# A change to a kernel

A Trainium2 kernel in Tile. Each change is traced through the code before it is run; then its result is given, and at the end why.

## The inputs

From the reference program:

~~~python
D_MODEL = 1024
BATCH = 1
SEQ = 512
DEPTH = 1
HEAD_DIM = 64
N_HEADS_DSA = 8
N_HEADS_MOBA = 8
N_IDX_HEADS = 4
IDX_DIM = 64
DSA_TOPK = 256
MOBA_BLOCK = 256
MOBA_TOPK = 3
N_BUCKETS = 32
MAX_DISTANCE = 128
D_FF = 2816
Q_BLOCK = 128
MOBA_Q_CHUNK = 32
EPS = 1e-6
W_DSA = N_HEADS_DSA * HEAD_DIM
W_MOBA = N_HEADS_MOBA * HEAD_DIM
W_IDX_Q = N_IDX_HEADS * IDX_DIM
SPLIT_SIZES = (W_DSA, W_DSA, W_DSA, W_MOBA, W_MOBA, W_MOBA, W_IDX_Q, IDX_DIM, N_IDX_HEADS, 2 * D_MODEL)
SPLIT_POINTS = tuple(int(v) for v in np.cumsum(SPLIT_SIZES)[:-1])
D_IN = int(sum(SPLIT_SIZES))
kernel_name = 'hybrid_dsa_moba_gated_macaron'
_drawn_inputs = setup_inputs
def setup_inputs(seed: int = 0) -> dict:
    key = jax.random.key(seed)
    ks = jax.random.split(key, 20)
    f32 = jnp.float32
    L = DEPTH
    def dense(k, shape):
        return jax.random.normal(k, shape, f32) * (shape[-2] ** -0.5)
    def gain(k, shape):
        return 1.0 + 0.02 * jax.random.normal(k, shape, f32)
    return {
        'x': jax.random.normal(ks[0], (BATCH, SEQ, D_MODEL), f32),
        'ffn1_norm': gain(ks[1], (L, D_MODEL)),
        'ffn1_w_gu': dense(ks[2], (L, D_MODEL, 2 * D_FF)),
        'ffn1_w_down': dense(ks[3], (L, D_FF, D_MODEL)),
        'mix_norm': gain(ks[4], (L, D_MODEL)),
        'w_in': dense(ks[5], (L, D_MODEL, D_IN)),
        'b_gate': 0.1 * jax.random.normal(ks[6], (L, 2 * D_MODEL), f32),
        'q_norm_dsa': gain(ks[7], (L, HEAD_DIM)),
        'k_norm_dsa': gain(ks[8], (L, HEAD_DIM)),
        'q_norm_moba': gain(ks[9], (L, HEAD_DIM)),
        'k_norm_moba': gain(ks[10], (L, HEAD_DIM)),
        'w_branch_dsa': dense(ks[11], (L, W_DSA, D_MODEL)),
        'w_branch_moba': dense(ks[12], (L, W_MOBA, D_MODEL)),
        'w_out': dense(ks[13], (L, D_MODEL, D_MODEL)),
        'ffn2_norm': gain(ks[14], (L, D_MODEL)),
        'ffn2_w_gu': dense(ks[15], (L, D_MODEL, 2 * D_FF)),
        'ffn2_w_down': dense(ks[16], (L, D_FF, D_MODEL)),
        'rel_bias': 0.1 * jax.random.normal(ks[17], (N_BUCKETS, N_HEADS_DSA + N_HEADS_MOBA), f32),
    }
def setup_inputs(seed=0):
    import zlib
    import numpy as np
    out = dict(_drawn_inputs(seed))
    spreads = {}
    factors = {'ffn1_norm': 4.873,
     'mix_norm': 5.413,
     'b_gate': 8.0,
     'q_norm_dsa': 8.0,
     'k_norm_dsa': 8.0,
     'q_norm_moba': 8.0,
     'k_norm_moba': 8.0,
     'ffn2_norm': 7.302,
     'rel_bias': 5.91}
    for name, (base, spread) in spreads.items():
        noise = np.random.default_rng([zlib.crc32(name.encode()), seed]).standard_normal(out[name].shape)
        drawn = base * np.exp(spread * noise) if base else spread * noise
        out[name] = __import__('jax').numpy.asarray(drawn.astype(out[name].dtype))
    for name, factor in factors.items():
        out[name] = (out[name] * factor).astype(out[name].dtype)
    return out
~~~

## The kernel

This version passes the check below.

~~~python
import math
from contextlib import ExitStack
import numpy as np
import concourse.bass as bass
import concourse.tile as tile
from concourse import mybir
from concourse._compat import with_exitstack
from concourse.masks import make_identity
F32 = mybir.dt.float32
F32R = mybir.dt.float32r
AF = mybir.ActivationFunctionType
ALU = mybir.AluOpType
P = 128
S = 512
D = 1024
F = 2816
DH = 64
NB = 32
TOPK = 128
EPS = 1e-6
BIG = 1e30
NQ = S // P
KD = D // P
C_QA, C_KA, C_VA, C_QB, C_KB, C_VB, C_QI, C_KI, C_G = 0, 512, 1024, 1536, 2048, 2560, 3072, 3328, 3396
NOSYNC = mybir.DependencyInfo(mybir.DependencyClass.NoSync, mybir.DependencyReason.DATA)
def f32(ap):
    return ap.bitcast(F32)
@with_exitstack
def block_kernel(ctx, tc, x, n1, wgu1, wd1, nmix, w_in, b_gate, qn_a, kn_a, qn_b, kn_b,
                 wb_a, wb_b, w_out, n2, wgu2, wd2, rel_bias, onehot, out):
    nc = tc.nc
    def pool(name, bufs=1, **kw):
        return ctx.enter_context(tc.tile_pool(name=name, bufs=bufs, **kw))
    cp = pool("const")
    sb = pool("sb")
    ps = pool("ps", space=bass.MemoryType.PSUM)
    dr = pool("dr", space=bass.MemoryType.DRAM)
    uid = [0]
    group = {"kind": None, "ops": [], "load": None}
    def table_op(kind, *a, **k):
        def after(prior, make):
            op = make()
            for x in prior:
                tc.add_manual_dep(op.ins, x.ins.name, NOSYNC, reason="table set")
            return op
        if group["kind"] != kind:
            prior, group["kind"], group["ops"], group["load"] = group["ops"][-16:], kind, [], None
            group["load"] = after(prior, lambda: nc.scalar.preload_act_table_set(kind))
        op = after([group["load"]], lambda: nc.scalar.activation(*a, **k))
        group["ops"].append(op)
        return op
    def sigmoid(*a, **k):
        table_op("sigmoid_and_others", *a, AF.Sigmoid, **k)
    def log_exp(out, src, fn, **k):
        table_op("natural_log_exp_and_others", out, src, fn, **k)
    ctx.enter_context(tc.manual_schedule(engines={mybir.EngineType.PE}))
    def T(tag, bufs, shape=(P, S), dt=F32, p=sb):
        uid[0] += 1
        return p.tile(list(shape), dt, tag=tag, name=f"{tag}{uid[0]}", bufs=bufs)
    def tmp(dt=F32):
        return T("tmp", 7, (P, S), dt)
    def lt():
        return T("lt", 4)
    def mmps():
        return T("mm", 3, p=ps)
    def sps():
        return T("s", 2, p=ps)
    def tps():
        return T("pt", 2, p=ps)
    def wunit(src, nk, c0, n, eng=nc.gpsimd):
        raw, hi, lo = (T(t, 3, (P, 1024), dt)[:, : nk * n].rearrange("p (k c) -> p k c", k=nk)
                       for t, dt in (("raw", F32), ("whi", F32R), ("wlo", F32R)))
        nc.sync.dma_start(raw, src[:, c0:c0 + n].rearrange("(k p) c -> p k c", p=P))
        nc.scalar.activation(hi, raw, AF.Copy)
        eng.tensor_sub(lo, raw, f32(hi))
        return hi, lo
    def mm3(pt, wh, wl, xh, xl, start, stop):
        nc.tensor.matmul(pt, wh, xh, start=start, stop=False)
        nc.tensor.matmul(pt, wh, xl, start=False, stop=False)
        nc.tensor.matmul(pt, wl, xh, start=False, stop=stop)
    def run(gen):
        for _ in gen:
            pass
    def together(gens, before=lambda k: None):
        for k, _ in enumerate(zip(*gens)):
            before(k)
        for g in gens:
            run(g)
    def mmk(pt, w, xs):
        wh, wl = w
        n = wh.shape[1]
        for k in range(n):
            mm3(pt, wh[:, k, :], wl[:, k, :], xs[k][0], xs[k][1], k == 0, k == n - 1)
            yield
    def split(tag, bufs, src, shape=(P, S)):
        hi = T(tag, bufs, shape, F32R)
        lo = T(tag, bufs, shape, F32R)
        nc.scalar.activation(hi, src, AF.Copy)
        nc.vector.tensor_sub(lo, src, f32(hi))
        return hi, lo
    ident = cp.tile([P, P], F32, name="ident")
    make_identity(nc, ident)
    onesd = cp.tile([P, P], F32, name="onesd")
    nc.gpsimd.memset(onesd, 1.0 / D)
    bd = cp.tile([P, P], F32R, name="bd")
    nc.gpsimd.memset(f32(bd), 0.0)
    nc.gpsimd.memset(f32(bd)[0:DH, 0:DH], 1.0 / DH)
    nc.gpsimd.memset(f32(bd)[DH:P, DH:P], 1.0 / DH)
    idle = lt()
    nc.vector.memset(idle, 0.0)
    warm = T("o", 1, p=ps)
    for _ in range(10):
        nc.tensor.matmul(warm[:, 0:S // 4], idle[:, 0:P], idle[:, 0:S // 4], start=True, stop=True)
    G_N1, G_MIX, G_N2, G_BG, G_QA, G_KA, G_QB, G_KB = 0, 8, 16, 24, 40, 41, 42, 43
    grow = cp.tile([8, P], F32, name="grow")
    nc.sync.dma_start(grow, n1[0].rearrange("(k p) -> k p", p=P))
    xn = []
    def load_x(c):
        xn.append(T("a", 16).rearrange("p (t c) -> p t c", t=NQ))
        nc.sync.dma_start(xn[c], x[:, c * P:(c + 1) * P].rearrange("(t p) c -> p t c", p=P))
    gT = cp.tile([P, 44], F32, name="gT")
    gp = tps()
    nc.tensor.transpose(gp[:, 0:8], grow, ident[0:8, 0:8])
    nc.vector.tensor_copy(gT[:, 0:8], gp[:, 0:8])
    epst = cp.tile([P, 1], F32, name="epst")
    nc.gpsimd.memset(epst, EPS)
    gqk = cp.tile([P, 4], F32, name="gqk")
    grow2 = cp.tile([36, P], F32, name="grow2")
    def load_gains():
        for r, a, n in ((G_MIX, nmix, 8), (G_N2, n2, 8), (G_BG, b_gate, 16)):
            nc.sync.dma_start(grow2[r - 8:r - 8 + n, :], a[0].rearrange("(k p) -> k p", p=P))
        for r, a in ((G_QA, qn_a), (G_KA, kn_a), (G_QB, qn_b), (G_KB, kn_b)):
            for e in range(2):
                nc.sync.dma_start(grow2[r - 8:r - 7, e * DH:(e + 1) * DH], a[0:1, :])
    def turn_gains():
        gp = tps()
        nc.tensor.transpose(gp[:, 0:36], grow2, ident[0:36, 0:36])
        nc.vector.tensor_copy(gT[:, 8:44], gp[:, 0:36])
        for i, f in enumerate((0.0625, -0.5, 0.0625, -0.5)):
            nc.vector.tensor_scalar(gqk[:, i:i + 1], gT[:, G_QA + i:G_QA + i + 1], f, None, op0=ALU.mult)
    def blocks(a):
        return a.rearrange("p (t c) -> p t c", c=P)
    def rev(a):
        o = a[:, P - 1:P]
        return bass.AP(o.tensor, o.offset, [list(o.ap[0]), [P, NQ], [-1, P]])
    def gcol(i):
        return gT[:, i:i + 1]
    h = [cp.tile([P, S], F32, name=f"h{c}") for c in range(KD)]
    def scaled(c, g0, src):
        xh = T("x", 16, (P, S), F32R)
        xl = T("x", 16, (P, S), F32R)
        g = gcol(g0 + c)
        nc.scalar.activation(xh, src, AF.Copy, scale=g)
        nc.vector.scalar_tensor_tensor(xl, src, g, f32(xh), op0=ALU.mult, op1=ALU.subtract)
        return xh, xl
    def squares(c, ssum):
        if c == 0:
            nc.scalar.activation(ssum, h[c], AF.Square)
        else:
            sq = tmp()
            nc.scalar.activation(sq, h[c], AF.Square)
            nc.vector.tensor_add(ssum, ssum, sq)
    def norm_tile(c, g0, ssum):
        x2 = scaled(c, g0, h[c])
        squares(c, ssum)
        return x2
    def rsqrt_parts(v):
        y, b = tmp(), tmp()
        log_exp(y, v, AF.Ln, bias=epst)
        log_exp(y, y, AF.Exp, scale=-0.5)
        nc.vector.scalar_tensor_tensor(b, v, EPS, y, op0=ALU.add, op1=ALU.mult)
        nc.vector.tensor_mul(b, b, y)
        return y, b
    def norm_r(ssum):
        p = tps()
        nc.tensor.matmul(p, onesd, ssum, start=True, stop=True)
        y, b = rsqrt_parts(p)
        r = T("R", 1)
        nc.vector.tensor_scalar(y, y, -0.5, None, op0=ALU.mult)
        nc.vector.scalar_tensor_tensor(r, b, -3.0, y, op0=ALU.add, op1=ALU.mult)
        return r
    PARTS = ((0, 8), (8, 8), (16, 6))
    def ffn(xs, norm, wgu, wd, after, eng, prep, before):
        tiles = []
        def start(f, eng=nc.gpsimd):
            if f < F // P:
                for pt, c0 in ((mmps(), f * P), (sps(), F + f * P)):
                    tiles.append((pt, mmk(pt, wunit(wgu, KD, c0, P, eng), xs)))
        start(0, eng)
        prep()
        together([t[1] for t in tiles], before)
        start(1)
        next(tiles[2][1])
        r = norm()
        for f0, nf in PARTS:
            acts = []
            for f in range(f0, f0 + nf):
                if f > 1:
                    start(f)
                if f in hooks:
                    hooks.pop(f)()
                (pg, gg), (pu, gu) = tiles.pop(0), tiles.pop(0)
                run(gg)
                run(gu)
                g1, s, u1 = tmp(), tmp(), tmp()
                nc.vector.tensor_mul(g1, pg, r)
                sigmoid(s, g1)
                nc.vector.tensor_mul(u1, pu, r)
                nc.vector.tensor_mul(g1, g1, s)
                nc.vector.tensor_mul(u1, g1, u1)
                acts.append(split("a", 16, u1))
            last = f0 + nf == F // P
            for c in range(KD):
                pd = mmps()
                run(mmk(pd, wunit(wd[f0 * P:(f0 + nf) * P], nf, c * P, P), acts))
                nc.vector.scalar_tensor_tensor(h[c], pd, 0.5, h[c], op0=ALU.mult, op1=ALU.add)
                if last:
                    after(c)
    xs1 = []
    ss1 = T("os", 1)
    def turn_x(c):
        if c < KD:
            p = tps()
            for t in range(NQ):
                nc.tensor.transpose(p[:, t * P:(t + 1) * P], xn[c][:, t, :], ident)
            xs1.append(scaled(c, G_N1, p))
            nc.scalar.activation(h[c], p, AF.Copy)
    load_x(0)
    def prep1():
        for c in range(1, KD):
            load_x(c)
        turn_x(0)
        turn_x(1)
    def norm1():
        for c in range(KD):
            squares(c, ss1)
        return norm_r(ss1)
    tab = cp.tile([NB + 1, 16], F32, name="tab")
    nc.gpsimd.memset(tab, BIG)
    fd = dr.tile([16, 640], F32, name="fd")
    ohs = []
    def load_tables():
        nc.sync.dma_start(tab[0:NB, :], rel_bias)
        for i in range(2):
            ohs.append(tmp()[0:NB + 1, 0:320])
            nc.sync.dma_start(ohs[i], onehot[:, i * 320:(i + 1) * 320])
        nc.scalar.activation(tab[0:NB, :], tab[0:NB, :], AF.Copy, scale=-1.0)
    def make_tables():
        for i in range(2):
            p = tps()
            nc.tensor.matmul(p[0:16, 0:320], tab, ohs[i], start=True, stop=True)
            frev = tmp()[0:16, 0:320]
            nc.vector.tensor_copy(frev, p[0:16, 0:320])
            nc.sync.dma_start(fd[:, i * 320:(i + 1) * 320], frev)
    hooks = {3: load_gains, 5: turn_gains, 8: load_tables, 10: make_tables}
    def bias_tile(hd):
        t = T("bias", 2)
        f0 = fd[hd:hd + 1, 0:S]
        nc.sync.dma_start(t, bass.AP(f0.tensor, f0.offset, [[1, P], [1, S]]))
        return t
    us = []
    ss2 = T("os", 1)
    ffn(xs1, norm1, wgu1, wd1, lambda c: us.append(norm_tile(c, G_MIX, ss2)), nc.vector, prep1, lambda k: turn_x(k + 2))
    steps = [0]
    late = []
    def later(n, fn):
        late.append((steps[0] + n, fn))
    def tick():
        steps[0] += 1
        for x in [x for x in late if x[0] <= steps[0]]:
            late.remove(x)
            x[1]()
    def flush():
        while late:
            late.pop(0)[1]()
    def unit(src, nk, c0, xs, post):
        p = mmps()
        for _ in mmk(p, wunit(src, nk, c0, P), xs):
            tick()
            yield
        post(p)
    def proj(c0, post):
        return unit(w_in, KD, c0, us, post)
    def ki_post(p):
        kx = tmp()
        nc.vector.tensor_mul(kx, p, r2)
        for e in range(2):
            nc.scalar.activation(ki[0][e * DH:(e + 1) * DH, :], kx[0:DH, :], AF.Copy)
        for e in range(2):
            nc.vector.tensor_sub(ki[1][e * DH:(e + 1) * DH, :], kx[0:DH, :], f32(ki[0])[0:DH, :])
        wx = tmp()
        nc.scalar.activation(blocks(wx)[DH:DH + 4], rev(kx)[DH:DH + 4], AF.Copy, scale=0.5)
        def tok():
            p = tps()
            for t in range(NQ):
                nc.tensor.transpose(p[:, t * 4:(t + 1) * 4], wx[DH:DH + 4, t * P:(t + 1) * P],
                                    ident[DH:DH + 4, DH:DH + 4])
            nc.vector.tensor_copy(wtok.rearrange("p t c -> p (t c)"), p[:, 0:16])
        later(9, tok)
    def qi_post(p):
        qx = tmp()
        nc.vector.tensor_mul(blocks(qx), rev(p), rev(r2))
        qi.append(split("a", 16, qx))
    def qk_post(p, gain, flip, dst):
        q1 = tmp()
        nc.vector.tensor_mul(q1, p, r2)
        sq = tmp()
        sh, sl = tmp(F32R), tmp(F32R)
        nc.scalar.activation(sh, q1, AF.Square)
        nc.gpsimd.tensor_mul(sq, q1, q1)
        nc.gpsimd.tensor_sub(sl, sq, f32(sh))
        def norm():
            p2 = mmps()
            nc.tensor.matmul(p2, bd, sh, start=True, stop=False)
            nc.tensor.matmul(p2, bd, sl, start=False, stop=True)
            y, b = rsqrt_parts(p2)
            nc.vector.scalar_tensor_tensor(b, b, -3.0, y, op0=ALU.add, op1=ALU.mult)
            if flip:
                nc.vector.tensor_mul(blocks(y), rev(q1), rev(b))
            else:
                nc.vector.tensor_mul(y, q1, b)
            hi, lo = T("qkv", 8, (P, S), F32R), T("qkv", 8, (P, S), F32R)
            nc.scalar.activation(hi, y, AF.Copy, scale=gain)
            nc.vector.scalar_tensor_tensor(lo, y, gain, f32(hi), op0=ALU.mult, op1=ALU.subtract)
            dst.extend([hi, lo])
        later(9, norm)
    def v_post(p, dst):
        vx = tmp()
        nc.vector.tensor_mul(vx, p, r2)
        def turn():
            pt = tps()
            for t in range(NQ):
                nc.tensor.transpose(pt[:, t * P:(t + 1) * P], vx[:, t * P:(t + 1) * P], ident)
            v = T("v", 2, (P, NQ, 2, 2, DH), F32R)
            src = pt.rearrange("p (t e d) -> p t e d", t=NQ, e=2)
            nc.scalar.activation(v[:, :, :, 0, :], src, AF.Copy)
            nc.vector.tensor_sub(v[:, :, :, 1, :], src, f32(v)[:, :, :, 0, :])
            dst.append(v.rearrange("p t e s d -> p t e (s d)"))
        later(6, turn)
    def qkv(br, pr):
        q, k, v = [], [], []
        c0 = (C_QA, C_QB)[br] + pr * P
        g = 2 * br
        return (q, k, v), [proj(c0, lambda p: qk_post(p, gqk[:, g:g + 1], True, q)),
                           proj(c0 + 512, lambda p: qk_post(p, gqk[:, g + 1:g + 2], False, k)),
                           proj(c0 + 1024, lambda p: v_post(p, v))]
    ki = [T("a", 16, (P, S), F32R) for _ in range(2)]
    qi = []
    wtok = cp.tile([P, NQ, 4], F32, name="wtok")
    WOFF = (0, 0, 256, 640)
    work = cp.tile([P, 1152], F32, name="work")
    def score(qt, hd):
        W = P * (qt + 1)
        acc = work[:, WOFF[qt]:WOFF[qt] + W]
        b = slice((hd % 2) * DH, (hd % 2) * DH + DH)
        qh, ql = (a[b, qt * P:(qt + 1) * P] for a in qi[hd // 2])
        p = sps()
        mm3(p[:, 0:W], qh, ql, ki[0][b, 0:W], ki[1][b, 0:W], True, True)
        rl = tmp()
        nc.scalar.activation(rl[:, 0:W], p[:, 0:W], AF.Relu, scale=0.125)
        wc = wtok[:, qt, hd:hd + 1]
        if hd == 0:
            nc.vector.tensor_scalar(acc, rl[:, 0:W], wc, None, op0=ALU.mult)
        else:
            nc.vector.scalar_tensor_tensor(acc, rl[:, 0:W], wc, acc, op0=ALU.mult, op1=ALU.add)
        if hd == 3:
            dg = acc[:, qt * P:W]
            nc.gpsimd.affine_select(out=dg, in_=dg, pattern=[[-1, P]], compare_op=ALU.is_ge, fill=-3e38,
                                    base=P - 1, channel_multiplier=-1)
    def topk(qt):
        W = P * (qt + 1)
        acc = work[:, WOFF[qt]:WOFF[qt] + W]
        for _ in range(TOPK // 8):
            m8 = T("m8", 4, (P, 8))
            nc.vector.max(out=m8, in_=acc)
            nc.vector.match_replace(out=acc, in_to_replace=m8, in_values=acc, imm_value=-2e38)
        nc.vector.tensor_scalar(acc, acc, -2e38, BIG, op0=ALU.not_equal, op1=ALU.mult)
    PTW = 1664
    pts = [[cp.tile([P, PTW], F32R, name=f"pt{i}{j}") for j in range(2)] for i in range(2)]
    for i in range(2):
        for j in range(2):
            nc.gpsimd.memset(f32(pts[i][j])[:, 1408:1536], 0.0)
    def attention(br, pairs, outs, extra):
        sel = br == 0
        bias, prob, tms, osum = {}, {}, {}, {}
        def table(hd):
            if hd < 8:
                bias[hd] = bias_tile(br * 8 + hd)
        def masks(i):
            if sel and i < 32 and i % 4:
                hd, qt = divmod(i, 4)
                W = P * (qt + 1)
                m = T("TM", 2)
                nc.gpsimd.tensor_add(m[:, 0:W], bias[hd][:, S - W:S], work[:, WOFF[qt]:WOFF[qt] + W])
                tms[i] = m[:, 0:W]
        def logits(i):
            if i >= 32:
                return
            hd, qt = divmod(i, 4)
            if qt == 0:
                table(hd + 1)
            e = hd % 2
            b = slice(e * DH, e * DH + DH)
            q, k, _ = pairs[hd // 2]
            W = P * (qt + 1)
            N = max(W, 256)
            p = sps()
            mm3(p[:, 0:N], q[0][b, qt * P:(qt + 1) * P], q[1][b, qt * P:(qt + 1) * P],
                k[0][b, 0:N], k[1][b, 0:N], True, True)
            masks(i + 1)
            pe = lt()
            st = T("st", 8, (P, 4))
            nc.vector.tensor_tensor_reduce(out=pe[:, 0:W], in0=p[:, 0:W],
                                           in1=tms.pop(i) if i in tms else bias[hd][:, S - W:S],
                                           scale=1.0, scalar=3e38, op0=ALU.add, op1=ALU.min, accum_out=st[:, 0:1])
            log_exp(pe[:, 0:W], pe[:, 0:W], AF.Exp, bias=st[:, 0:1], scale=-1.0, accum_out=st[:, 1:2])
            nc.vector.reciprocal(st[:, 2:3], st[:, 1:2])
            nc.vector.tensor_scalar(pe[:, 0:W], pe[:, 0:W], st[:, 2:3], None, op0=ALU.mult)
            prob[i] = pe
        def turn(i):
            hd, qt = divmod(i, 4)
            pe = prob.pop(i)
            pp = tps()
            for kt in range(qt + 1):
                nc.tensor.transpose(pp[:, kt * P:(kt + 1) * P], pe[:, kt * P:(kt + 1) * P], ident)
            def dst(a):
                o = a[:, qt * P + P - 1:qt * P + P]
                return bass.AP(o.tensor, o.offset, [list(o.ap[0]), [384, qt + 1], [-1, P]])
            src = pp[:, 0:(qt + 1) * P].rearrange("p (k c) -> p k c", c=P)
            pth, ptl = pts[hd % 2]
            nc.scalar.activation(dst(pth), src, AF.Copy)
            nc.vector.tensor_sub(dst(ptl), src, dst(f32(pth)))
        def values(hd):
            e = hd % 2
            v = pairs[hd // 2][2][0]
            pth, ptl = pts[hd % 2]
            po = T("o", 1, p=ps)
            for kt in range(NQ):
                q0 = min(kt, 2) * P
                c = 384 * kt + q0
                nc.tensor.matmul(po[:, q0:S], v[:, kt, e, :], pth[:, c:c + S - q0], start=kt == 0, stop=False)
                nc.tensor.matmul(po[:, q0:S], v[:, kt, e, :], ptl[:, c:c + S - q0], start=False, stop=kt == NQ - 1)
            if e == 0:
                osum[0] = T("os", 1)
            ot = lt()
            nc.scalar.activation(ot[0:DH, :], po[DH:P, :], AF.Copy)
            nc.vector.tensor_add(osum[0][e * DH:(e + 1) * DH, :], po[0:DH, :], ot[0:DH, :])
            if e == 1:
                outs.append(split("a", 16, osum[0]))
        table(0)
        logits(0)
        yield 2
        logits(1)
        yield 1
        for i in range(32):
            logits(i + 2)
            yield 1
            turn(i)
            yield 1
            if i % 4 == 1 and i > 4:
                values(i // 4 - 1)
            if extra:
                extra.pop(0)()
            yield 1
        yield 3
        values(7)
    def weave(att, filler, ahead):
        for _ in range(ahead):
            next(filler, None)
        for n in att:
            for _ in range(n):
                next(filler, None)
    def chain(units):
        for u in units:
            yield from u
    def gate(gi, keep):
        def post(p):
            g1 = T("qkv", 8) if 3 <= gi < KD else tmp()
            nc.vector.tensor_mul(g1, p, r2)
            keep[gi] = g1
        return proj(C_G + gi * P, post)
    def branch(wb, c, o, post):
        return unit(wb, 4, c * P, o, post)
    def opened(gi):
        g1 = gates.pop(gi)
        sigmoid(g1, g1, bias=gcol(G_BG + gi))
        return g1
    moba, dsa, jobs_b, jobs_a = [], [], [], []
    for br, pairs, jobs in ((1, moba, jobs_b), (0, dsa, jobs_a)):
        for pr in range(4):
            t, units = qkv(br, pr)
            pairs.append(t)
            jobs.append(units)
    ps3 = [mmps() for _ in range(3)]
    gens = [mmk(p, wunit(w_in, KD, C_QB + 512 * i, P), us) for i, p in enumerate(ps3[:2])]
    together(gens)
    for k, _ in enumerate(mmk(ps3[2], wunit(w_in, KD, C_VB, P), us)):
        if k == 0:
            r2 = norm_r(ss2)
    qk_post(ps3[0], gqk[:, 2:3], True, moba[0][0])
    qk_post(ps3[1], gqk[:, 3:4], False, moba[0][1])
    v_post(ps3[2], moba[0][2])
    for c0, post in ((C_KI, ki_post), (C_QI, qi_post), (C_QI + P, qi_post)):
        run(proj(c0, post))
    ob, oa = [], []
    extra = [lambda qt=qt, hd=hd: score(qt, hd) for qt in range(1, NQ) for hd in range(4)]
    gates = {}
    fill = chain(jobs_b[1] + jobs_b[2] + jobs_b[3] + jobs_a[0] + [gate(KD + c, gates) for c in range(2)])
    weave(attention(1, moba, ob, extra), fill, 12)
    run(fill)
    for qt in range(1, NQ):
        topk(qt)
    mixb = [T("a", 16) for _ in range(KD)]
    for c in range(KD):
        if c + 2 < KD:
            run(gate(KD + c + 2, gates))
        g1 = opened(KD + c)
        run(branch(wb_b, c, ob, lambda p: nc.vector.tensor_mul(mixb[c], p, g1)))
    fill = chain(jobs_a[1] + jobs_a[2] + jobs_a[3] + [gate(c, gates) for c in range(5)])
    weave(attention(0, dsa, oa, []), fill, 12)
    run(fill)
    flush()
    mixed = []
    for c in range(KD):
        if c + 5 < KD:
            run(gate(c + 5, gates))
        g1 = opened(c)
        ma = tmp()
        run(branch(wb_a, c, oa, lambda p: nc.vector.tensor_mul(ma, p, g1)))
        nc.vector.tensor_add(ma, ma, mixb[c])
        mixed.append(split("qkv", 8, ma) if c >= 4 else split("a", 16, ma))
    ss3 = T("os", 1)
    xs2 = []
    def wout_post(c, p):
        nc.vector.tensor_add(h[c], p, h[c])
        xs2.append(norm_tile(c, G_N2, ss3))
    ps2 = [mmps() for _ in range(2)]
    together([mmk(p, wunit(w_out, KD, c * P, P), mixed) for c, p in enumerate(ps2)])
    for c, p in enumerate(ps2):
        wout_post(c, p)
    for c in range(2, KD):
        run(unit(w_out, KD, c * P, mixed, lambda p: wout_post(c, p)))
    def emit(c):
        p = sps()
        for t in range(NQ):
            nc.tensor.transpose(p[:, t * P:(t + 1) * P], h[c][:, t * P:(t + 1) * P], ident)
        o = tmp()
        nc.scalar.activation(o, p, AF.Copy)
        nc.sync.dma_start(out[:, c * P:(c + 1) * P].rearrange("(t p) c -> p t c", p=P),
                          o.rearrange("p (t c) -> p t c", t=NQ))
    def emit_late(c):
        if c:
            emit(c - 1)
    ffn(xs2, lambda: norm_r(ss3), wgu2, wd2, emit_late, nc.gpsimd, lambda: None, lambda k: None)
    emit(KD - 1)
def _onehot():
    i = np.arange(640)
    d = 511 - i
    df = np.maximum(d, 1).astype(np.float32)
    large = 16 + (np.log(df / np.float32(16)) / np.float32(math.log(8)) * np.float32(16)).astype(np.int32)
    b = np.where(d < 16, d, np.minimum(large, NB - 1))
    b = np.where(d < 0, NB, b)
    return (np.arange(NB + 1)[:, None] == b[None, :]).astype(np.float32)
_INS = ["x", "ffn1_norm", "ffn1_w_gu", "ffn1_w_down", "mix_norm", "w_in", "b_gate", "q_norm_dsa", "k_norm_dsa",
        "q_norm_moba", "k_norm_moba", "w_branch_dsa", "w_branch_moba", "w_out", "ffn2_norm", "ffn2_w_gu",
        "ffn2_w_down", "rel_bias"]
def kernel(**inputs):
    import concourse.bacc as bacc
    from concourse.bass_utils import run_bass_kernel_spmd
    nc = bacc.Bacc("TRN2", target_bir_lowering=False, num_devices=1)
    arrays, args = {}, []
    def add(name, a):
        arrays[f"in_{name}_dram"] = a
        args.append(nc.dram_tensor(f"in_{name}_dram", a.shape, mybir.dt.from_np(a.dtype), kind="ExternalInput").ap())
    for name in _INS:
        a = np.ascontiguousarray(inputs[name])
        if a.ndim == 3:
            a = a[0]
        add(name, a)
    add("onehot", _onehot())
    o = nc.dram_tensor("out_0_dram", (S, D), F32, kind="ExternalOutput").ap()
    with tile.TileContext(nc) as tc:
        block_kernel(tc, *args, o)
    r = run_bass_kernel_spmd(nc, [arrays], core_ids=[0])
    return r.results[0]["out_0_dram"].reshape(1, S, D)
~~~

## The check

Each version is built for the chip and then run in the instruction-level simulator with its race detector on. The run must end, and the outputs must be finite and agree with the reference within bounds. A version can fail by a data race, a semaphore race, a deadlock, NaN or inf, wrong values, a read of memory that it has not written, or a refusal by the build. The simulator fills memory that was never written with NaN and refuses most reads of bytes that still belong to an earlier tile. Tile gives a tile its slot at its first write; tiles of one tag take their slots in the order in which the code first writes them, while other ready work may be reordered; a deadlock over slots is found when the kernel is built.

## Change 1, to the kernel above

~~~diff
--- before.py
+++ after.py
@@ -58,9 +58,7 @@
         uid[0] += 1
         return p.tile(list(shape), dt, tag=tag, name=f"{tag}{uid[0]}", bufs=bufs)
     def tmp(dt=F32):
-        return T("tmp", 7, (P, S), dt)
-    def lt():
-        return T("lt", 4)
+        return T("tmp", 8, (P, S), dt)
     def mmps():
         return T("mm", 3, p=ps)
     def sps():
@@ -92,12 +90,14 @@
         for k in range(n):
             mm3(pt, wh[:, k, :], wl[:, k, :], xs[k][0], xs[k][1], k == 0, k == n - 1)
             yield
-    def split(tag, bufs, src, shape=(P, S)):
-        hi = T(tag, bufs, shape, F32R)
-        lo = T(tag, bufs, shape, F32R)
+    def pair_a():
+        return T("a", 16, (P, S), F32R), T("a", 16, (P, S), F32R)
+    def split(dst, src):
+        hi, lo = dst
         nc.scalar.activation(hi, src, AF.Copy)
         nc.vector.tensor_sub(lo, src, f32(hi))
-        return hi, lo
+        return dst
+    HALF = (slice(0, DH), slice(DH, P))
     ident = cp.tile([P, P], F32, name="ident")
     make_identity(nc, ident)
     onesd = cp.tile([P, P], F32, name="onesd")
@@ -106,7 +106,7 @@
     nc.gpsimd.memset(f32(bd), 0.0)
     nc.gpsimd.memset(f32(bd)[0:DH, 0:DH], 1.0 / DH)
     nc.gpsimd.memset(f32(bd)[DH:P, DH:P], 1.0 / DH)
-    idle = lt()
+    idle = tmp()
     nc.vector.memset(idle, 0.0)
     warm = T("o", 1, p=ps)
     for _ in range(10):
@@ -208,7 +208,7 @@
                 nc.vector.tensor_mul(u1, pu, r)
                 nc.vector.tensor_mul(g1, g1, s)
                 nc.vector.tensor_mul(u1, g1, u1)
-                acts.append(split("a", 16, u1))
+                acts.append(split(pair_a(), u1))
             last = f0 + nf == F // P
             for c in range(KD):
                 pd = mmps()
@@ -284,10 +284,10 @@
     def ki_post(p):
         kx = tmp()
         nc.vector.tensor_mul(kx, p, r2)
-        for e in range(2):
-            nc.scalar.activation(ki[0][e * DH:(e + 1) * DH, :], kx[0:DH, :], AF.Copy)
-        for e in range(2):
-            nc.vector.tensor_sub(ki[1][e * DH:(e + 1) * DH, :], kx[0:DH, :], f32(ki[0])[0:DH, :])
+        for b in HALF:
+            nc.scalar.activation(ki[0][b, :], kx[0:DH, :], AF.Copy)
+        for b in HALF:
+            nc.vector.tensor_sub(ki[1][b, :], kx[0:DH, :], f32(ki[0])[0:DH, :])
         wx = tmp()
         nc.scalar.activation(blocks(wx)[DH:DH + 4], rev(kx)[DH:DH + 4], AF.Copy, scale=0.5)
         def tok():
@@ -300,8 +300,12 @@
     def qi_post(p):
         qx = tmp()
         nc.vector.tensor_mul(blocks(qx), rev(p), rev(r2))
-        qi.append(split("a", 16, qx))
-    def qk_post(p, gain, flip, dst):
+        for e, b in enumerate(HALF):
+            q = T("a", 16, (P, S), F32R)
+            nc.scalar.activation(q[b, :], qx[b, :], AF.Copy)
+            nc.vector.tensor_sub(q[HALF[1 - e], :], qx[b, :], f32(q)[b, :])
+            qi.append(q)
+    def qk_post(p, gain, isq, dst):
         q1 = tmp()
         nc.vector.tensor_mul(q1, p, r2)
         sq = tmp()
@@ -315,14 +319,22 @@
             nc.tensor.matmul(p2, bd, sl, start=False, stop=True)
             y, b = rsqrt_parts(p2)
             nc.vector.scalar_tensor_tensor(b, b, -3.0, y, op0=ALU.add, op1=ALU.mult)
-            if flip:
+            t = T("q" if isq else "k", 2, (P, 2, S), F32R)
+            if isq:
                 nc.vector.tensor_mul(blocks(y), rev(q1), rev(b))
+                low = t
             else:
                 nc.vector.tensor_mul(y, q1, b)
-            hi, lo = T("qkv", 8, (P, S), F32R), T("qkv", 8, (P, S), F32R)
-            nc.scalar.activation(hi, y, AF.Copy, scale=gain)
-            nc.vector.scalar_tensor_tensor(lo, y, gain, f32(hi), op0=ALU.mult, op1=ALU.subtract)
-            dst.extend([hi, lo])
+                low = T("kl", 2, (P, S), F32R)
+            for e, h1 in enumerate(HALF):
+                h2 = HALF[1 - e]
+                g = gain[h1]
+                nc.scalar.activation(t[h1, e, :], y[h1, :], AF.Copy, scale=g)
+                if not isq:
+                    nc.scalar.activation(t[h2, e, :], y[h1, :], AF.Copy, scale=g)
+                nc.vector.scalar_tensor_tensor(t[h2, e, :] if isq else low[h1, :], y[h1, :], g, f32(t)[h1, e, :],
+                                               op0=ALU.mult, op1=ALU.subtract)
+            dst.extend([t] if isq else [t, low])
         later(9, norm)
     def v_post(p, dst):
         vx = tmp()
@@ -352,10 +364,11 @@
     def score(qt, hd):
         W = P * (qt + 1)
         acc = work[:, WOFF[qt]:WOFF[qt] + W]
-        b = slice((hd % 2) * DH, (hd % 2) * DH + DH)
-        qh, ql = (a[b, qt * P:(qt + 1) * P] for a in qi[hd // 2])
+        b = HALF[hd % 2]
+        q = qi[hd][:, qt * P:(qt + 1) * P]
         p = sps()
-        mm3(p[:, 0:W], qh, ql, ki[0][b, 0:W], ki[1][b, 0:W], True, True)
+        nc.tensor.matmul(p[:, 0:W], q, ki[0][:, 0:W], start=True, stop=False)
+        nc.tensor.matmul(p[:, 0:W], q[b], ki[1][b, 0:W], start=False, stop=True)
         rl = tmp()
         nc.scalar.activation(rl[:, 0:W], p[:, 0:W], AF.Relu, scale=0.125)
         wc = wtok[:, qt, hd:hd + 1]
@@ -386,13 +399,14 @@
         def table(hd):
             if hd < 8:
                 bias[hd] = bias_tile(br * 8 + hd)
+        def rows(qt):
+            return T(f"l{qt}", 1, (P, P * (qt + 1)))
         def masks(i):
             if sel and i < 32 and i % 4:
                 hd, qt = divmod(i, 4)
                 W = P * (qt + 1)
-                m = T("TM", 2)
-                nc.gpsimd.tensor_add(m[:, 0:W], bias[hd][:, S - W:S], work[:, WOFF[qt]:WOFF[qt] + W])
-                tms[i] = m[:, 0:W]
+                tms[i] = rows(qt)
+                nc.gpsimd.tensor_add(tms[i], bias[hd][:, S - W:S], work[:, WOFF[qt]:WOFF[qt] + W])
         def logits(i):
             if i >= 32:
                 return
@@ -400,22 +414,22 @@
             if qt == 0:
                 table(hd + 1)
             e = hd % 2
-            b = slice(e * DH, e * DH + DH)
-            q, k, _ = pairs[hd // 2]
+            b = HALF[e]
+            (q,), (k, kl), _ = pairs[hd // 2]
             W = P * (qt + 1)
             N = max(W, 256)
             p = sps()
-            mm3(p[:, 0:N], q[0][b, qt * P:(qt + 1) * P], q[1][b, qt * P:(qt + 1) * P],
-                k[0][b, 0:N], k[1][b, 0:N], True, True)
+            qb = q[:, e, qt * P:(qt + 1) * P]
+            nc.tensor.matmul(p[:, 0:N], qb, k[:, e, 0:N], start=True, stop=False)
+            nc.tensor.matmul(p[:, 0:N], qb[b], kl[b, 0:N], start=False, stop=True)
             masks(i + 1)
-            pe = lt()
+            pe = tms.pop(i) if i in tms else rows(qt)
             st = T("st", 8, (P, 4))
-            nc.vector.tensor_tensor_reduce(out=pe[:, 0:W], in0=p[:, 0:W],
-                                           in1=tms.pop(i) if i in tms else bias[hd][:, S - W:S],
+            nc.vector.tensor_tensor_reduce(out=pe, in0=p[:, 0:W], in1=pe if sel and qt else bias[hd][:, S - W:S],
                                            scale=1.0, scalar=3e38, op0=ALU.add, op1=ALU.min, accum_out=st[:, 0:1])
-            log_exp(pe[:, 0:W], pe[:, 0:W], AF.Exp, bias=st[:, 0:1], scale=-1.0, accum_out=st[:, 1:2])
+            log_exp(pe, pe, AF.Exp, bias=st[:, 0:1], scale=-1.0, accum_out=st[:, 1:2])
             nc.vector.reciprocal(st[:, 2:3], st[:, 1:2])
-            nc.vector.tensor_scalar(pe[:, 0:W], pe[:, 0:W], st[:, 2:3], None, op0=ALU.mult)
+            nc.vector.tensor_scalar(pe, pe, st[:, 2:3], None, op0=ALU.mult)
             prob[i] = pe
         def turn(i):
             hd, qt = divmod(i, 4)
@@ -442,11 +456,11 @@
                 nc.tensor.matmul(po[:, q0:S], v[:, kt, e, :], ptl[:, c:c + S - q0], start=False, stop=kt == NQ - 1)
             if e == 0:
                 osum[0] = T("os", 1)
-            ot = lt()
+            ot = tmp()
             nc.scalar.activation(ot[0:DH, :], po[DH:P, :], AF.Copy)
             nc.vector.tensor_add(osum[0][e * DH:(e + 1) * DH, :], po[0:DH, :], ot[0:DH, :])
             if e == 1:
-                outs.append(split("a", 16, osum[0]))
+                outs.append(split(pair_a(), osum[0]))
         table(0)
         logits(0)
         yield 2
@@ -475,7 +489,7 @@
             yield from u
     def gate(gi, keep):
         def post(p):
-            g1 = T("qkv", 8) if 3 <= gi < KD else tmp()
+            g1 = T("kl", 2) if gi in (3, 4) else tmp()
             nc.vector.tensor_mul(g1, p, r2)
             keep[gi] = g1
         return proj(C_G + gi * P, post)
@@ -528,7 +542,12 @@
         ma = tmp()
         run(branch(wb_a, c, oa, lambda p: nc.vector.tensor_mul(ma, p, g1)))
         nc.vector.tensor_add(ma, ma, mixb[c])
-        mixed.append(split("qkv", 8, ma) if c >= 4 else split("a", 16, ma))
+        if c < 4:
+            m = T("qk"[c % 2], 2, (P, 2, S), F32R)
+            dst = m[:, 0, :], m[:, 1, :]
+        else:
+            dst = pair_a()
+        mixed.append(split(dst, ma))
     ss3 = T("os", 1)
     xs2 = []
     def wout_post(c, p):
~~~

### Trace

**1. Hunks in order.**
- `tmp` goes from 7 to 8 slots. `lt` (4) is removed.
- `split(dst, src)` now takes its destination. `pair_a` and `HALF` are new.
- `idle` becomes a `tmp`.
- `ki_post` is a spelling change only.
- `qi_post` makes one "a" tile per head, with hi and lo in opposite halves.
- `qk_post.norm` writes "q" (P,2,S), "k" (P,2,S) and "kl" (P,S), two slots each, instead of "qkv".
- `score` and `logits` use a K=128 matmul plus a K=64 matmul.
- `rows(qt)` uses tags l0..l3 with one slot each, replacing "TM" and `lt`.
- `ot` becomes a `tmp`.
- Gates 3 and 4 go to "kl", gates 5–7 to `tmp`.
- `mixed` for c<4 goes to "q"/"k", for c>=4 to "a".

**2. Space.** Removed per partition: lt 8, qkv 16, TM 4 KiB, 28 in total. Added: one tmp 2, q 8, k 8, kl 4, rows 0.5+1+1.5+2=5, giving 27 KiB. The sum shrinks by 1 KiB.

**3. Is the product algebra intact?** For q, head e: `t[h1, e, :]` is hi, and the subtract writes `t[h2, e, :]` as lo. For k, `t[h1, e]` and `t[h2, e]` both hold hi, since each is an ACT copy of `y[h1]` times `g`; `kl[h1]` holds lo. The first matmul sums over 128 rows: qhi·khi + qlo·khi. The second, `qb[b]` with `kl[b, 0:N]`, adds qhi·klo. These are the three old terms. All 128 rows of `t[:, e, :]` are written for both e, and both halves of `kl` are written by the two trips. N=256 at qt=0 reads written columns.

**4. Score.** `qi` receives head 0,1 then 2,3, so `qi[hd]` is the right head, with hi at `HALF[hd % 2]` and lo opposite. `ki[0]` carries the same hi in both halves and `ki[1]` the same lo. Three terms again; the [P,512] bank gets one start and one stop.

**5. Are the cross-half operands legal?** In `scalar_tensor_tensor(t[h2, e, :], y[h1, :], g, f32(t)[h1, e, :])`, in0, in1 and `g = gain[h1]` all start at the same partition, 0 or 64. The two-input quadrant hang named by the Trainium skill's VectorE page needs differing input quadrants, so it does not arise. Only the output moves, as in `ki_post`. In `qi_post` both inputs are on `b`. ACT reads `y[h1]` and `g` together and writes `t[h2]`. These F32R tiles are written by ACT or DVE through the F32R view.

**6. A K=128 matmul then a K=64 one into one bank: a row-tile collision?** The Trainium skill's PSUM page names two writes from different row tiles of one tiling mode. Here the first matmul occupies all row groups, including those of the second, so they are not two disjoint row tiles of one mode. The pair sits on the in-order PE stream and matmuls complete in program order by the TensorE page. A small residue remains, because mixed sizes are not spelled out there.

**7. `rows(qt)` with one slot.** `logits(i+2)` is emitted in trip i and calls `masks(i+3)`, which reuses the slot of i-1. `turn(i-1)` was emitted in trip i-1, so its reader precedes. Trip 0: `masks(3)` is l3's first tile of the DSA call. Trip 2: `logits(4)` uses l0, whose tile 0 was turned in trip 0. Last: `logits(31)` in trip 29, tile 27 turned in trip 27. Without masks (MoBA) `rows` is taken inside `logits`, later still. No cycle.

**8. In-place add.** `in1=pe if sel and qt`: with sel and qt>0, `masks(i)` ran in `logits(i-1)`, so `tms` has i and `pe` is written by GpSimd. With qt=0 or MoBA, `in1` is bias and `pe` is only output. The in-place operand overlaps its output exactly, with the same pattern, and in0 is the only PSUM input.

**9. Pair slots.** q, k and kl keep two pairs, as eight qkv slots did. Filler nexts stand at 15+3i when trip i begins. Pair 2's q norm comes near tick 42, and pair 0's last logits(7) in trip 5 at 30. Pair 3's norm near 66; logits(15) in trip 13 at 54. Next branch's pair 0 near 90; logits(23) in trip 21 at 78. Pair 1's k norm is near tick 25 relative to the filler start, while `logits(8)` comes at 33, so `(q,), (k, kl)` unpacks filled lists.

**10. Gates 3 and 4 in "kl": can they wait on a tile still needed?** DSA filler: nine units of eight steps, then gates. Gate 3 is unit 12, its post at next 105; gate 4's at 113. `logits(31)` is emitted at 102. Both posts follow the last kl read. Gate 3 replaces pair 2's kl, gate 4 pair 3's. F32 in a same-size slot is fine.

**11. `tmp` pressure.** In `qk_post`, q1, sh, sl stay for 9 ticks while the next unit's four arrive at 8: seven, then six once sq is read. sh and sl free at the norm matmuls before y is written. `ot` is transient: six held plus `ot` fits eight. During ramp-up kx and wx make 6+2=8. At the DSA tail gates 0–2 plus `ot` make four. In the mixing loop c=2: gates 2, 5, 6, 7 and `ma`, five.

**12. "a" and `mixed`.** Before the loop, mixb 8 + oa 8 = 16. c=0..3 use q, k, q, k: four double tiles in four slots whose attention readers are done. At c=4 five mixb are read and two slots needed; c=5: 6 read, 4 used; c=6: 7, 6; c=7: 8, 8. It fits. `mmk` takes `m[:, 0, :]` and `m[:, 1, :]` as hi and lo, as [P,512]. The MoBA phase holds at most ki 2, qi 4, ob 8 = 14.

**13. Leftover names.** Every `lt()` and old-style `split` call is converted. `split` returns its pair, and `HALF` precedes all uses.

**14. Weighing.** No race, unwritten read or slot cycle was found. The riskiest new access is the 128-row `matmul(p[:, 0:N], qb, k[:, e, 0:N]...)`, closed by the pair of writes `t[h1, e, :]` and `t[h2, e, :]`; next is the single-slot `rows`, closed by `turn(i)` preceding its reuse. The forecast is a pass.

Verdict before the run: it passes the check (chance of passing: 88 in 100).

### Result

The version passed the check.

## Why change 1 passed

A near version deadlocked:

~~~text
DeadlockException: Deadlock detected!
Tile kl1253_6143 (needed by I-6144, InstTensorTensor from kernel.py::493) is waiting for a slot of tag 'kl' of pool 'sb' (bufs=2); all of that tag's slots are held by kl1237_6048, kl1244_6094.
Tile mm1277_6266 (needed by I-6273, InstMatmult from kernel.py::76) is waiting for a slot of tag 'mm' of pool 'ps' (bufs=3); all of that tag's slots are held by mm1249_6112, mm1260_6172, mm1271_6231.
Tile whi1298_6347 (needed by I-6350, InstActivation from kernel.py::72) is waiting for a slot of tag 'whi' of pool 'sb' (bufs=3); all of that tag's slots are held by whi1279_6268, whi1285_6294, whi1291_6320.
[cut]
~~~

From that version to this one:

~~~diff
--- before.py
+++ after.py
@@ -490,5 +490,5 @@
     def gate(gi, keep):
         def post(p):
-            g1 = T("kl", 2) if 3 <= gi < KD else tmp()
+            g1 = T("kl", 2) if gi in (3, 4) else tmp()
             nc.vector.tensor_mul(g1, p, r2)
             keep[gi] = g1
~~~

The place that separates the two versions is where the five late gates wait. The mixing loop runs `gate(c + 5, gates)` before `opened(c)`, so gate 5 is written while gates 3 and 4 are still unread. `T("kl", 2)` has two slots, and `if gi in (3, 4) else tmp()` gives both to gates 3 and 4, after the last attention read of `kl`. Gates 5 to 7 go to `tmp`. There the loop peaks at five live tiles of eight, for example gates 2, 5, 6, 7 and `ma` at c=2.

The near version had `3 <= gi < KD`. Counting names from the code, `kl1253` is gate 5's tile, and its holders `kl1237` and `kl1244` are gates 3 and 4. Without that tile the multiply cannot read `mm1249`. Gates 6 and 7 hold `mm1260` and `mm1271` in the same way, so branch 2's `mm1277` gets no bank. PE follows code order under `manual_schedule`, so branches 3 and 4 never run, and their posts are the last readers of gates 3 and 4. The `whi` line is backlog behind this.

The rule is in the code and the message: a slot is freed only after its tile's last reader, and here that reader sits behind the waiter.

The trace in hindsight. The forecast was right. Step 10 with step 11 decided it: gate 3's post at next 105 and gate 4's at 113 both follow `logits(31)` at 102, and gates 5 to 7 fit in `tmp` with five tiles live. Recounted, these hold, as do 28 against 27 KiB and the 16 "a" slots. Step 14 ranked the 128-row matmul and `rows` as riskiest and left out the gate slots, where the near version broke. The pass settles slot cycles and simulator values for this version. Step 6 rested partly on inference about a 128-row and a 64-row matmul sharing a bank; a simulator pass does not settle that on a chip (not run).

To carry over. When tiles produced ahead of use move to a tag with fewer slots, count how many are live before the first is read, and check that the last reader of each holder does not sit behind the waiting write in PE order.
